# A change to a kernel

A Trainium2 kernel in raw Bass. Each change is traced through the code before it is run; then its result is given, and at the end why.

## The inputs

From the reference program:

~~~python
D_MODEL = 1024
BATCH = 1
SEQ = 256
DEPTH = 1
DEC_BATCH = 8
DEC_SEQ = 1
PAST_LEN = 2048
PAGE_SIZE = 128
D_RNN = D_MODEL
RNN_HEADS = 16
RNN_BLOCK = D_RNN // RNN_HEADS
CONV_W = 4
RG_C = 8.0
SSD_EXPAND = 2
D_INNER = SSD_EXPAND * D_MODEL
SSD_HEAD_DIM = 64
SSD_HEADS = D_INNER // SSD_HEAD_DIM
SSD_GROUPS = 4
HEADS_PER_GROUP = SSD_HEADS // SSD_GROUPS
D_STATE = 128
SSD_CONV_DIM = D_INNER + 2 * SSD_GROUPS * D_STATE
CHUNK = 128
N_EXPERTS = 32
TOP_K = 4
D_EXPERT = D_MODEL
SWIGLU_LIMIT = 7.0
SWIGLU_ALPHA = 1.702
EXPERT_BLOCK = 128
EPS = 1e-6
IN_SPLITS = (D_RNN,
             2 * D_RNN,
             2 * D_RNN + D_INNER,
             2 * D_RNN + D_INNER + SSD_CONV_DIM,
             2 * D_RNN + D_INNER + SSD_CONV_DIM + SSD_HEADS,
             2 * D_RNN + D_INNER + SSD_CONV_DIM + SSD_HEADS + D_MODEL)
N_IN = IN_SPLITS[-1] + D_MODEL
kernel_name = 'hybrid_rglru_ssd_moe_step'
~~~

The reference program's inputs, by name, type and shape:

~~~text
x_prompt: float32 [1, 256, 1024]
x_sample: float32 [8, 1, 1024]
state_lru_conv: float32 [1, 8, 3, 1024]
state_lru_h: float32 [1, 8, 1024]
state_ssd_conv: float32 [1, 8, 3, 3072]
state_ssd: float32 [1, 8, 32, 64, 128]
norm_mix: float32 [1, 1024]
w_in: float32 [1, 1024, 9248]
conv_lru_w: float32 [1, 4, 1024]
conv_lru_b: float32 [1, 1024]
w_rg: float32 [1, 16, 64, 64]
b_rg: float32 [1, 16, 64]
w_ig: float32 [1, 16, 64, 64]
b_ig: float32 [1, 16, 64]
lam: float32 [1, 1024]
w_proj_a: float32 [1, 1024, 1024]
conv_ssd_w: float32 [1, 4, 3072]
conv_ssd_b: float32 [1, 3072]
dt_bias: float32 [1, 32]
a_log: float32 [1, 32]
d_skip: float32 [1, 32]
ssd_norm: float32 [1, 2048]
w_proj_b: float32 [1, 2048, 1024]
w_out: float32 [1, 1024, 1024]
norm_ffn: float32 [1, 1024]
w_router: float32 [1, 1024, 32]
b_router: float32 [1, 32]
w_gate_up: float32 [1, 32, 1024, 2048]
b_gate_up: float32 [1, 32, 2048]
w_down: float32 [1, 32, 1024, 1024]
b_down: float32 [1, 32, 1024]
norm_final: float32 [1024]
~~~

## The kernel

This version passes the check below. Parts that the changes do not touch are left out, as marked.

~~~python
from contextlib import ExitStack
import concourse.bass as bass
from concourse import mybir
from concourse.alu_op_type import AluOpType as ALU
ACT = mybir.ActivationFunctionType
F32 = mybir.dt.float32
U32 = mybir.dt.uint32
I32 = mybir.dt.int32
AXX = mybir.AxisListType.X
P = 128
D = 1024
KT = D // P
TP = 256
TS = 8
NT = TP + TS
# ... lines 16 to 22 left out
E, TOPK, SLOTS = 32, 4, 64
MAXP = -(-NT // SLOTS)
EPS = 1e-6
# ... lines 26 to 28 left out
NCONV = 32
GATE, Z, GA, GB, NPLAIN = 0, 8, 24, 32, 40
# ... lines 31 to 36 left out
BIG = 4 * SLOT
HALF = BIG // 2
# ... lines 39 to 46 left out
def build(nc, a):
    with ExitStack() as ctx:
        def sb(name, shape, dt=F32):
            return ctx.enter_context(nc.sbuf_tensor(name, shape, dt))
        def sem(name):
            return ctx.enter_context(nc.semaphore(name))
        ring = sb("ring", [P, NSLOT * SLOT])
        pc_t = sb("plain_conv", [P, (NPLAIN + NCONV) * NT])
        plain_t, conv_t = pc_t[:, 0:NPLAIN * NT], pc_t[:, NPLAIN * NT:(NPLAIN + NCONV) * NT]
        xT_t = sb("xT", [P, KT * NT])
        exn_t = sb("exn", [P, SLOT + KT * NT])
        ex_t, xnT_t = exn_t[:, 0:SLOT], exn_t[:, SLOT:SLOT + KT * NT]
        ident = sb("ident", [P, P])
        ones = sb("ones", [P, P])
        before = sb("before", [P, P])
# ... lines 62 to 71 left out
        xT, xnT = (v[:, :].rearrange("p (k n) -> p k n", n=NT) for v in (xT_t, xnT_t))
# ... lines 73 to 130 left out
        bc = [v.rearrange("p (b w n) -> p b w n", b=4, w=2) for v in (conv_t[:, BT * NT:BT * NT + 1024], arena(7168, 1024))]
# ... lines 132 to 136 left out
        u_tok = [exn_t[:, D * t:D * t + D] for t in range(2)]
# ... lines 138 to 148 left out
        xt = plain_t[:, 0:D].rearrange("p (k s) -> p k s", k=KT)
        ht_last = plain_t[:, 0:512].rearrange("p (c s) -> p c s", c=4)
        y_out = plain_t[:, D:2 * D]
        bias_rows = plain_t[:, D:2 * D]
        n_final = conv_t[:, 0:D]
# ... lines 154 to 159 stand in the diff
                size = 1
                for n in shape:
                    size *= n
# ... lines 163 to 172 left out
        scratch = scratch_in(plain_t[:, 2 * D:LOW], LOW - 2 * D)
        one_of = scratch(E + 2)
        slot_of = scratch(3, E + 2)
        top = scratch(3, 8)
        scratch = scratch_in(conv_t[:, BIG:NCONV * NT], NCONV * NT - BIG)
        mark, gates_e = scratch(3, E), scratch(3, E)
        most, passes_f, passes = scratch(1), scratch(1), scratch(1).bitcast(I32)
        scratch = scratch_in(exn_t[:, 4096:4160], 64)
        steps_f, rstd_u, gate_sum, ssq_p = scratch(MAXP), scratch(3), scratch(3), scratch(3)
        ssq, ssq_h = scratch(3), scratch(3, 2)
        pg = rstd_t[:, 0:3 * P].rearrange("p (t w s) -> p t w s", t=3, w=2)
        pgt = rstd_t[:, 3 * P:3 * P + NT]
# ... lines 185 to 187 left out
        eps_col = small[:, 712:713]
        y_rms = rstd[:, 0, :]
        ROWS = (P, P, TS)
# ... lines 191 to 194 left out
        ps = [ctx.enter_context(nc.psum_tensor(f"bank{i}", [P, 512], F32)) for i in range(8)]
# ... lines 196 to 208 left out
        index = {name: n for n, (name, _) in enumerate(uses)}
        assert len(index) == len(uses)
        nth = {name: sum(w == who for _, w in uses[:index[name]]) for name, who in uses}
        def bank(name):
            return ps[2 + index[name] % 6]
        filled, emptied = sem("psum_filled"), {"v": sem("psum_emptied_by_dve"), "s": sem("psum_emptied_by_act")}
        def open_bank(name):
            if index[name] >= 6:
                prev, who = uses[index[name] - 6]
                nc.tensor.wait_ge(emptied[who], nth[prev] + 1)
            return bank(name)
        def take_bank(eng, name):
            eng.wait_ge(filled, index[name] + 1)
            return bank(name)
        names = """a_ready y_half y_half_copied left_scaled out_left ac_stored acc2_emptied acc_emptied acc_ready bc_stored bias_loaded router_set branch_gated down_bias_loaded cdec_exp
            cdec_ready comb_emptied comb_filled conv_done conv_step da_exp dec_exp dec_in diag_ready
            dskip_loaded dskip_spread dt_exp dt_z ex_set fin_filled final_loaded fs_stored0 fs_stored1
            g1_ready ga_ready gated_ready gates_exp gates_in gates_loaded gates_set copy_ready u1_ready h_ready
            ha_ready heads_loaded hist_loaded hist_stored hl_stored ht_filled ht_ready ident_set lam_abs lam_exp
# ... lines 228 to 234 stand in the diff
        st_loaded, st_stored = [sem(f"st_loaded{i}") for i in range(4)], [sem(f"st_stored{i}") for i in range(4)]
        place = [(2, 1), (0, 1), (1, 1), (0, 2), (2, 2), (3, 1), (1, 2), (0, 3)]
        m_spread, c_spread = [sem(f"m_spread{i}") for i in range(2)], [sem(f"c_spread{i}") for i in range(2)]
        x_loaded = [sem(f"x_loaded{t}") for t in range(3)]
        bc_landed = [sem(f"bc_landed{i}") for i in range(2)]
        p_comb = [ps[6], ps[7], ps[4], ps[5]]
        p_u = [[ps[2], ps[6]], [ps[3], ps[7]], [ps[4], ps[5]]]
# ... lines 242 to 248 stand in the diff
        unit_landed = [sem(f"unit_landed{i}") for i in range(PLACES)]
        half_landed = [sem(f"half_landed{i}") for i in range(PLACES)]
        columns_landed = [sem(f"columns_landed{i}") for i in range(2)]
# ... lines 252 to 259 left out
        def mm(out, w, x, start, stop):
            return nc.tensor.matmul(out, w, x, start=start, stop=stop)
        block = ctx.enter_context(nc.Block())
        @block.sync
        def _(sp):
# ... lines 265 to 312 left out
            def load_columns(j, c, n, h, landed):
                dst = unit[n][:, HALF:BIG].rearrange("p (s n) -> p s n", s=4)
                sp.dma_start(dst[:, :, 512 * h:512 * h + 512], unit_of(j, c)[:, 4:8, 512 * h:512 * h + 512]).then_inc(landed, 16)
            for w, k in ((a["w_proj_a"], KT), (a["w_proj_b"], 2 * KT), (a["w_out"], KT)):
                width = SLOT // k
                wv = w[0].rearrange("(k p) c -> p k c", p=P)
                for c in range(D // width):
# ... lines 320 to 325 left out
                    if k == 2 * KT and c == 4:
                        sp.wait_ge(S["ysum_ready"], GROUPS + 1)
                        sp.wait_ge(S["yz_ready"], GROUPS + 1)
                        sp.wait_ge(filled, index["gb3"] + 1)
# ... lines 330 to 342 left out
            def load_pair(p, m, q, first=0, split=(), final=False):
# ... lines 344 to 358 left out
                if final:
# ... lines 360 to 362 left out
            def load_pairs(p):
# ... lines 364 to 370 left out
                load_pair(p, PAIRS // PLACES, 0, final=True)
            load_pairs(0)
            sp.wait_ge(S["passes_ready"], 1)
            n_passes = sp.value_load(passes[TS - 1:TS, 0:1], min_val=1, max_val=MAXP)
            with sp.If(n_passes > 1):
                with sp.Fori(1, n_passes) as p:
# ... lines 377 to 380 left out
                    load_half(0, 3, 3, 1, half_landed[3])
                    for h in range(2):
                        load_half(0, 4, 4, h, half_landed[4] if h else unit_landed[4])
# ... lines 384 to 395 stand in the diff
            nc.gpsimd.memset(ones[:, :], 1.0)
            link(nc.gpsimd.memset(ident[:, :], 0.0))
            nc.gpsimd.affine_select(out=ident[:, :], in_=ident[:, :], compare_op=ALU.not_equal, fill=1.0,
                                    base=0, pattern=[[-1, P]], channel_multiplier=1).then_inc(S["ident_set"], 1)
            nc.gpsimd.memset(cmask[:, :], 0.0)
            link(nc.gpsimd.memset(before[:, :], 1.0))
            nc.gpsimd.affine_select(out=cmask[:, :], in_=cmask[:, :], compare_op=ALU.is_ge, fill=NEG,
                                    base=0, pattern=[[1, P]], channel_multiplier=-1)
            nc.gpsimd.affine_select(out=before[:, :], in_=before[:, :], compare_op=ALU.is_gt, fill=0.0,
# ... lines 405 to 407 left out
            nc.gpsimd.iota(e_no[:, :], pattern=[[1, E]], base=0, channel_multiplier=0,
# ... lines 409 to 420 left out
            def outer_product(i):
                nc.gpsimd.tensor_tensor(outer[0], bc[0][:, i, 0].unsqueeze(1).to_broadcast([P, 16, NS]),
                                        x_s[:, :, i].unsqueeze(2).to_broadcast([P, 16, NS]), ALU.mult).then_inc(S["outer_ready"], 1)
            pool.wait_ge(S["diag_ready"], 1)
            nc.gpsimd.dma_start(ac_dram[:, :], acT[:, 0:TP]).then_inc(S["ac_stored"], 16)
            pool.wait_ge(S["silu_done"], 2)
            nc.gpsimd.dma_start(x_dram.rearrange("(t q) b -> q t b", q=P), conv[:, XS:XS + 16, TP:NT]).then_inc(S["xs_out"], 16)
            pool.wait_ge(S["xs_out"], 16)
            nc.gpsimd.dma_start(x_s, x_dram.rearrange("(r l) b -> r l b", r=P)).then_inc(S["xs_back"], 16)
            def spread(dst, c, g, landed):
                nc.gpsimd.dma_start(dst, ac_dram[HPG * g:HPG * g + HPG, CHUNK * c:CHUNK * c + CHUNK].unsqueeze(0)
                                    .to_broadcast([P, HPG, CHUNK])).then_inc(landed, 16)
            def load_bc(half):
                for g in range(GROUPS):
                    src = bc_dram[4 * half:4 * half + 4, :].rearrange("b (w g n) -> g b w n", w=2, g=GROUPS)[g]
                    nc.gpsimd.dma_start(bc[half][32 * g:32 * g + 32], src.unsqueeze(0).to_broadcast([32, 4, 2, NS])).then_inc(bc_landed[half], 16)
            def spread_m(i):
                spread(m_dec[i % 2], i // GROUPS, i % GROUPS, m_spread[i % 2])
# ... lines 439 to 441 left out
            pool.wait_ge(filled, index["ho"] + 1)
            pool.wait_ge(S["conv_done"], 2)
            spread_m(0)
            pool.wait_ge(S["bc_stored"], 16)
            load_bc(0)
            pool.wait_ge(S["smp_ready"], 1)
            pool.wait_ge(bc_landed[0], 64)
# ... lines 449 to 461 stand in the diff
                pool.wait_ge(filled, index[f"y{(i - 2) // GROUPS}{(i - 2) % GROUPS}"] + 1)
                spread_m(i)
                if i == 3:
# ... lines 465 to 475 left out
            pool.wait_ge(filled, index["y13"] + 1)
# ... lines 477 to 490 left out
            for t in range(2):
                pool.wait_ge(S["left_scaled"], t + 1)
                pool.wait_ge(S["rstd_ready"], 4 + t)
                nc.gpsimd.tensor_scalar(rows_out[t][:, 0:512], rows_out[t][:, 0:512], ssq[:, t:t + 1], None, ALU.mult).then_inc(S["out_left"], 1)
        @block.scalar
        def _(act):
# ... lines 497 to 508 left out
            nc.scalar.activation(x_sq[1], x_rows[:, 1, :], ACT.Square, accum_out=ssq0[:, 1:2]).then_inc(S["sq0_ready"], 1)
            def take_x(ks):
                for k in ks:
                    b = take_bank(act, f"x{k}")
                    nc.scalar.copy(xT[:, k, :], b[:, 0:NT]).then_inc(emptied["s"], 1)
            take_x(range(2))
            act.wait_ge(S["x_var"], 1)
            nc.scalar.activation(rms0, rms0, ACT.Sqrt).then_inc(S["rms_ready"], 1)
            take_x(range(2, KT))
            def take_tiles(first, end):
                for t in range(first, end):
                    act.wait_ge(S["acc_ready"], t + 1)
                    if t < NCONV:
                        nc.scalar.copy(cin[:, t, HIST:HIST + TP], ps[t % 2][:, 0:TP])
                        nc.scalar.copy(cin[:, t, S_IN:S_IN + TS], ps[t % 2][:, TP:NT]).then_inc(S["acc_emptied"], 1)
                    elif t < NCONV + NPLAIN:
                        to = t - NCONV if t < 56 else (t - 56 + GB if t < 64 else t - 64 + GA)
                        nc.scalar.copy(plain[:, to, :], ps[t % 2][:, 0:NT]).then_inc(S["acc_emptied"], 1)
                    else:
                        nc.scalar.copy(xnT[:, t - NCONV - NPLAIN, :], ps[t % 2][:, 0:NT]).then_inc(S["acc_emptied"], 1)
            take_tiles(0, 4)
            act.wait_ge(S["lam_abs"], 1)
            nc.scalar.activation(lt[1], lt[1], ACT.Exp, scale=-1.0).then_inc(S["lam_exp"], 1)
# ... lines 532 to 535 left out
            nc.scalar.activation(dtw[1], dtw[1], ACT.Exp, scale=-1.0).then_inc(S["dt_exp"], 1)
# ... lines 537 to 545 left out
            nc.scalar.copy(ho_cols.rearrange("p q r t -> p q t r"),
                           cin[:, :, TP:TP + HIST + TS].rearrange("p (q t) r -> p q t r", q=4)).then_inc(S["copy_ready"], 1)
            act.wait_ge(S["silu_done"], 3)
            nc.scalar.copy(bc_cols.rearrange("p b t -> p t b"), conv[:, BT:BT + 2 * GROUPS, TP:NT]).then_inc(S["copy_ready"], 1)
# ... lines 550 to 576 left out
            for t in range(KT):
                b = take_bank(act, f"rg{t}")
                nc.scalar.activation(lru[0][:, t, :], b[:, 0:NT], ACT.Sigmoid, bias=b_rg[:, t:t + 1]).then_inc(emptied["s"], 1)
                b = take_bank(act, f"ig{t}")
                nc.scalar.activation(lru[1][:, t, :], b[:, 0:NT], ACT.Sigmoid, bias=b_ig[:, t:t + 1]).then_inc(emptied["s"], 1)
# ... lines 582 to 598 left out
            for h in range(2):
                half = lru[0][:, 4 * h:4 * h + 4, :]
                nc.scalar.activation(half, half, ACT.Sqrt).then_inc(S["sqrt_done"], 1)
# ... lines 602 to 605 left out
            nc.scalar.copy(hl_cols.rearrange("p r t -> p t r"), conv[:, LX:LX + KT, TP - 1:NT]).then_inc(S["copy_ready"], 1)
# ... lines 607 to 654 left out
            act.wait_ge(filled, index["y13"] + 1)
# ... lines 656 to 671 left out
            def square_gated(tiles, cols, n):
                act.wait_ge(S["yz_ready"], n)
                nc.scalar.activation(plain[:, Z + tiles[0]:Z + tiles[1], cols], yT[:, tiles[0]:tiles[1], cols], ACT.Square).then_inc(S["ysq_ready"], 1)
# ... lines 675 to 683 left out
            nc.scalar.activation(y_rms, b[:, 0:NT], ACT.Sqrt, bias=eps_col, scale=4.0 / 2048).then_inc(emptied["s"], 1)
# ... lines 685 to 688 left out
            act.dma_start(b_router, a["b_router"].to_broadcast([P, E])).then_inc(S["router_loaded"], 16)
            for n in range(4):
                act.dma_start(bias_rows[E * n:E * n + E, :], a["b_gate_up"][0][:, D * (n % 2):D * (n % 2) + D]).then_inc(S["bias_loaded"], 16)
# ... lines 692 to 695 left out
            act.wait_ge(S["router_set"], 1)
            act.dma_start(y_out[0:E, :], a["b_down"][0]).then_inc(S["down_bias_loaded"], 16)
            def square_u(t, h):
                act.wait_ge(S["u_filled"], 3 * h + t + 1)
                nc.scalar.activation(u_junk[t][h][0:ROWS[t], :], p_u[t][h][0:ROWS[t], :], ACT.Square,
                                     accum_out=ssq_h[0:ROWS[t], t, h:h + 1]).then_inc(S["usq_ready"], 1)
            def root_u(t):
                act.wait_ge(S["part_ready"], t + 1)
                act.wait_ge(S["usq_ready"], 4 + t)
                nc.scalar.activation(ssq[0:ROWS[t], t:t + 1], ssq_h[0:ROWS[t], t, 1:2], ACT.Sqrt, bias=ssq_p[0:ROWS[t], t:t + 1],
                                     scale=1.0 / D).then_inc(S["urms_ready"], 1)
# ... lines 707 to 711 left out
            for h in range(2):
                for t, n in enumerate(ROWS):
                    act.wait_ge(S["rstd_ready"], t + 1)
                    scaled = u_tok[t][0:n, 512 * h:512 * h + 512] if t < 2 else us[32 * h:32 * h + n, :]
                    nc.scalar.activation(scaled.rearrange("n (s p) -> n s p", s=4),
                                         p_u[t][h][0:n, :].rearrange("n (p s) -> n s p", s=4), ACT.Copy,
                                         scale=rstd_u[0:n, t:t + 1]).then_inc(S["u_taken"], 1)
# ... lines 719 to 723 left out
            def squash(m, gate):
                act.wait_ge(S["g1_ready"], m + 1)
                nc.scalar.activation(h_act, gate, ACT.Sigmoid, scale=1.702).then_inc(S["sg_ready"], 1)
# ... lines 727 to 735 left out
            act.wait_ge(S["comb_emptied"], 2)
            act.wait_ge(S["down_bias_loaded"], 16)
            nc.scalar.copy(y_out[:, 0:1], y_out[:, 0:1]).then_inc(S["y_copied"], 1)
            act.wait_ge(S["passes_ready"], 1)
            n_passes = act.value_load(passes[TS - 1:TS, 0:1], min_val=1, max_val=MAXP)
            def take_pair(p, j, final=False, first=False):
                i = PAIRS * p + j
                if first:
                    with act.If(p < 1):
                        act.wait_ge(S["pg_filled"], 1)
                        nc.scalar.copy(pgt[0:E, :], p_pg[0:E, 0:NT]).then_inc(S["pgt_ready"], 1)
# ... lines 747 to 749 left out
                nc.scalar.copy(pgt, p_pg[:, 0:NT]).then_inc(S["pgt_ready"], 1)
                squash(2 * i + 1, g_last if final else p_gu[1][0][:, :])
                if final:
                    take_hidden(2 * i + 1, ht_last, p_ht_last)
                    nc.scalar.activation(rstd_u[:, 0:1], ones[:, 0:1], ACT.Sqrt)
                    act.wait_ge(S["y_half"], p + 1)
                    nc.scalar.copy(y_out[:, 0:512], p_y_last[0][:, :]).then_inc(S["y_half_copied"], 1)
                    return
                def take_y(x):
                    act.wait_ge(S["w_used"], 2 * UNITS * i + 10 + 2 * x)
                    for h in range(2):
                        ins = nc.scalar.copy(y_out[SLOTS * x:SLOTS * x + SLOTS, 512 * h:512 * h + 512], p_y[x][SLOTS * h:SLOTS * h + SLOTS, :])
# ... lines 762 to 767 left out
            with act.Fori(0, n_passes) as p:
# ... lines 769 to 772 left out
                    take_pair(p, j)
                with act.Fori(0, (PAIRS - 4) // 4) as q:
                    for n in range(4):
# ... lines 776 to 800 stand in the diff
            def turn(out, src, k):
                return nc.tensor.transpose(out, src, ident[0:k, 0:k])
            def keep_clock(n):
                for _ in range(n):
                    mm(ps[1][:, 0:P], ident[:, :], ident[:, :], True, True)
# ... lines 806 to 808 left out
            def turn_x(ks):
                for k in ks:
                    b = open_bank(f"x{k}")
                    for t, n in enumerate(ROWS):
                        ins = turn(b[:, P * t:P * t + n], x_rows[0:n, t, P * k:P * k + P], n)
                    ins.then_inc(filled, 1)
# ... lines 815 to 818 left out
            turn(b[:, 128:224], rows_b[0:96, :], 96).then_inc(filled, 1)
            turn_x((4, 5))
            b = open_bank("rs0")
            for t, n in enumerate(ROWS):
                pe.wait_ge(S["x_diag"], t + 1)
                ins = mm(b[:, P * t:P * t + n], ones[0:n, :], x_diag[0:n, t, 0:n], True, True)
            ins.then_inc(filled, 1)
# ... lines 826 to 850 left out
            for n in range(8):
# ... lines 852 to 855 left out
                if n % 4 == 3:
                    ins.then_inc(filled, 1)
# ... lines 858 to 860 left out
            turn(b[:, 64:80], rows_c[0:16, :], 16).then_inc(filled, 1)
# ... lines 862 to 868 left out
            ins.then_inc(filled, 1)
# ... lines 870 to 874 left out
            mm(b[:, 128:192], ones[0:HEADS, :], diag, True, True).then_inc(filled, 1)
# ... lines 876 to 880 left out
            ins.then_inc(filled, 1)
            pe.wait_ge(S["silu_done"], 3)
            for c in range(2):
                for g in range(GROUPS):
# ... lines 885 to 887 left out
                    ins.then_inc(filled, 1)
            for c in range(2):
# ... lines 890 to 892 left out
                ins.then_inc(filled, 1)
            for c in range(2):
# ... lines 895 to 898 left out
                ins.then_inc(filled, 1)
# ... lines 900 to 903 left out
            mm(b[:, TS:2 * TS], w, acT[:, TP:NT], True, True).then_inc(filled, 1)
            b = open_bank("bc")
            turn(b[0:TS * 2 * GROUPS, 0:NS], bc_cols.rearrange("p b t -> p (b t)"), P).then_inc(filled, 1)
# ... lines 907 to 909 left out
            def lru_gates(ts):
                for t in ts:
                    for w, n in enumerate(("rg", "ig")):
# ... lines 913 to 916 left out
                        ins.then_inc(filled, 1)
# ... lines 918 to 922 left out
            for g in range(GROUPS):
# ... lines 924 to 926 left out
                mm(b[:, :], b_tok[:, 0, g, :], xw[g % 2][:, 0].rearrange("p h q -> p (h q)"), True, True).then_inc(filled, 1)
# ... lines 928 to 932 left out
                ins.then_inc(filled, 1)
            pe.wait_ge(S["copy_ready"], 5)
            b = open_bank("hl")
            turn(b[0:KT * (1 + TS), 0:P], hl_cols.rearrange("p r t -> p (r t)"), P).then_inc(filled, 1)
            def ssd(c):
                for g in range(GROUPS):
# ... lines 939 to 950 left out
                    ins.then_inc(filled, 1)
# ... lines 952 to 979 left out
            ins.then_inc(filled, 1)
            project(9, KT, lambda k: plain[:, GATE + k, :], 0, 5, 7)
            pe.wait_ge(S["yr_ready"], 1)
            for g in range(GROUPS):
                b = open_bank(f"gb{g}")
                mm(b[:, 0:NT], ones[32 * g:32 * g + 1, :], y_rms[32 * g:32 * g + 1, :], True, True).then_inc(filled, 1)
# ... lines 986 to 998 left out
            def keep_busy(bank, n):
                for _ in range(n):
                    mm(bank[:, P:P + MAXP * SLOTS], ident[:, :], slot_no[:, 0:MAXP * SLOTS], True, True)
            pe.wait_ge(emptied["s"], sum(w == "s" for _, w in uses))
            pe.wait_ge(emptied["v"], sum(w == "v" for _, w in uses))
            for t in range(KT):
                project(12, KT, lambda k: plain[:, GA + k, :], 16, t, t + 1, ready=lambda k: (S["merged_ready"], k + 1))
                if t == 5:
                    pe.wait_ge(S["acc2_emptied"], KT + 4)
                    pe.wait_ge(S["router_set"], 2)
# ... lines 1009 to 1016 left out
            logits_of(range(4, KT)).then_inc(S["parts_filled"], 1)
            turn_u(1, 1, [3])
            pe.wait_ge(S["parts_taken"], 1)
            for t, n in enumerate(ROWS):
                ins = mm(p_logits[0:n, E * t:E * t + E], parts[:, P * t:P * t + n], one_of[:, 0:E], True, True)
            ins.then_inc(S["logits_filled"], 1)
            turn_u(2, 1, range(4))
            keep_busy(p_rank0, 2)
            pe.wait_ge(S["mark_ready"], 1)
            mm(p_rank0[:, 0:E], before[:, :], mark[:, 0, :], True, True).then_inc(S["rank0_filled"], 1)
# ... lines 1027 to 1033 stand in the diff
            mm(p_rank12[0:TS, E:2 * E], before[0:TS, 0:TS], mark[0:TS, 2, :], False, True).then_inc(S["rank12_filled"], 1)
            def gather(bank, ks, ts=range(3), ends=None):
                ends = ks[-1] if ends is None else ends
                for t in ts:
                    for k in ks:
                        out = bank[:, P * (k % 4):P * (k % 4) + P]
                        if t < 2:
                            ins = mm(out, u_tok[t][:, P * k:P * k + P], pick[:, t].rearrange("p w s -> p (w s)"), t == 0 and k == ks[0], False)
                        else:
                            rows = slice(32 * (k // 4), 32 * (k // 4) + TS)
                            ins = mm(out, us[rows, P * (k % 4):P * (k % 4) + P], pick[rows, t].rearrange("p w s -> p (w s)"), False, k == ends)
# ... lines 1045 to 1055 left out
            for t in range(3):
                pe.wait_ge(S["pick0_ready"], t + 1)
# ... lines 1058 to 1061 left out
            n_passes = pe.value_load(passes[TS - 1:TS, 0:1], min_val=1, max_val=MAXP)
            pe.wait_ge(S["bias_loaded"], 80)
            pe.wait_ge(S["u_taken"], 6)
            def turn_hidden(m, bank=p_ht):
                pe.wait_ge(S["ha_ready"], m + 1)
                cols = h_act.rearrange("p (q t) -> p t q", t=4)
                for c in range(4):
                    ins = turn(bank[:, P * c:P * c + P], cols[:, c, :], P)
                ins.then_inc(S["ht_filled"], 1)
            def combine(i, c):
                if c == 0 or c >= 4:
# ... lines 1073 to 1084 stand in the diff
                    n = (q + c) % PLACES
                    pe.wait_ge(unit_landed[n], 16 * (LAPS[n] * p + UNITS * m + q + (q + c) // PLACES + 1))
                    return unit[n]
                def half_arrived(slot, nth):
                    pe.wait_ge(half_landed[slot], 16 * (HALVES[slot] * p + nth))
                def second_half(c):
# ... lines 1091 to 1093 left out
                    if final and c == 3:
                        half_arrived(3, HALVES[3])
                def bias(x):
                    for n in range(4):
                        ins = mm(p_gu[x][n % 2][SLOTS * (n // 2):SLOTS * (n // 2) + SLOTS, :],
                           pick_e[E * n:E * n + E, x, :], e_bias[E * n:E * n + E, :], not (first and x == 0), False)
                    return ins
                def gate_up(x, k):
# ... lines 1102 to 1105 left out
                    cols = w[:, 2 * D * row:2 * D * row + 2 * D].rearrange("p (b q g t) -> p b g q t", b=2, g=2, t=4)
                    for n in range(4):
                        ins = mm(p_gu[x][n // 2][SLOTS * (n % 2):SLOTS * (n % 2) + SLOTS, :].rearrange("s (q t) -> s q t", t=4),
# ... lines 1109 to 1131 left out
                def columns_of(half):
                    def landed_of(x):
                        pe.wait_ge(columns_landed[half], 32 * p + 32)
# ... lines 1135 to 1141 left out
                pe.wait_ge(S["pick_e_ready"], i + 1)
                if first:
                    pe.wait_ge(S["early_taken"], p + 1)
                else:
                    pe.wait_ge(S["xt_left"], i + 1)
                    pe.wait_ge(S["xt_right"], i + 1)
                    bias(0)
                for k in range(KT):
                    if first and k == 2:
                        pe.wait_ge(S["xt_left"], i + 1)
                    if first and k == 4:
                        bias(0)
# ... lines 1154 to 1157 left out
                    if first and k == 3:
                        with pe.If(p < 1):
                            pe.wait_ge(S["gates_set"], 3)
                            for t, n in enumerate(ROWS):
                                ins = turn(p_pg[0:E, P * t:P * t + n], gates_e[0:n, t, :], n)
# ... lines 1163 to 1172 stand in the diff
                for k in range(KT):
                    gate_up(1, k)
                    if first and k == 3:
                        combine_all()
                    if k == (4 if first else 3):
                        pe.wait_ge(S["comb_emptied"], KT * i + KT + 2)
                        turn_hidden(2 * i)
                        pe.wait_ge(S["pg_ready"], i + 1)
                        for t, n in enumerate(ROWS):
# ... lines 1182 to 1184 left out
                if not final:
                    if first:
                        down(0, range(6))
                        turn_hidden(2 * i + 1)
# ... lines 1189 to 1191 left out
                    else:
# ... lines 1193 to 1195 left out
                        turn_hidden(2 * i + 1)
                    gather(p_xt[1], RIGHT, range(2))
                    gather_samples(p_xt)
# ... lines 1199 to 1221 stand in the diff
                    pe.wait_ge(S["pick_ready"], PAIRS * p)
                    pe.wait_ge(S["y_copied"], PAIRS * p + 1)
                    gather(p_early, range(2)).then_inc(S["early_filled"], 1)
                    gather_second()
                pair(p, 0, 0, first=True)
                for q in range(1, PLACES):
                    pair(p, 0, q)
                with pe.Fori(1, PAIRS // PLACES) as m:
# ... lines 1230 to 1235 stand in the diff
            V = nc.vector
            def done(name, ins):
                ins.then_inc(S[name], 1)
            V.memset(cin[:, :, 0:HIST], 0.0)
            done("ssq0_set", V.memset(ssq0, 1.0))
            V.memset(eps_col, EPS)
# ... lines 1242 to 1248 left out
            done("x_var", V.tensor_scalar(rms0, ssq0, 1.0 / D, EPS, ALU.mult, ALU.add))
            dve.wait_ge(S["rms_ready"], 1)
            link(V.reciprocal(rms0, rms0))
            for t in range(3):
                done("x_diag", V.tensor_scalar(x_diag[:, t, :], ident[:, :], rms0[:, t:t + 1], None, ALU.mult))
# ... lines 1254 to 1300 left out
            def convolve(t):
                dve.wait_ge(S["acc_emptied"], t + 1)
                o = conv[:, t, 0:TP]
                V.tensor_scalar(o, cin[:, t, 0:TP], cvec[:, 0, t:t + 1], cvec[:, 4, t:t + 1], ALU.mult, ALU.add).then_inc(S["conv_step"], 1)
# ... lines 1305 to 1362 left out
            dve.wait_ge(filled, index["ho"] + 1)
            for c in range(2):
                for g in range(GROUPS):
                    b = take_bank(dve, f"xs{c}{g}")
                    hs = slice(HPG * g, HPG * g + HPG)
                    V.tensor_tensor(xd[:, c, hs, :], b[:, :].rearrange("p (h q) -> p h q", q=HD),
                                    tok[:, c, hs].unsqueeze(2).to_broadcast([P, HPG, HD]), ALU.mult).then_inc(emptied["v"], 1)
# ... lines 1370 to 1393 left out
            for h in range(2):
                dve.wait_ge(S["sqrt_done"], h + 1)
                half = lru[0][:, 4 * h:4 * h + 4, :]
# ... lines 1397 to 1402 left out
            def weigh(g):
                hs = slice(HPG * g, HPG * g + HPG)
                if g > 1:
                    dve.wait_ge(filled, index[f"fs{g - 2}"] + 1)
# ... lines 1407 to 1493 left out
            for t in range(KT):
                dve.wait_ge(S["acc_ready"], 80 + t + 1)
                V.tensor_tensor(plain[:, GB + t, :], plain[:, GB + t, :], ps[t % 2][:, 0:NT], ALU.mult).then_inc(S["acc2_emptied"], 1)
# ... lines 1497 to 1515 left out
                done("pick_e_ready", V.tensor_copy(pick_e, one_of[:, bass.ds(2 * j, 2)].unsqueeze(2).to_broadcast([P, 2, SLOTS])))
# ... lines 1517 to 1525 left out
            done("router_set", V.tensor_tensor(w_router, w_router, n_ffn.unsqueeze(2).to_broadcast([P, KT, E]), ALU.mult))
# ... lines 1527 to 1534 left out
            for t in range(KT):
                dve.wait_ge(S["acc_ready"], 88 + t + 1)
                V.tensor_tensor(xT[:, t, :], xT[:, t, :], ps[t % 2][:, 0:NT], ALU.add).then_inc(S["acc2_emptied"], 1)
                if t == KT - 2:
                    for w, n in enumerate(ROWS):
                        dve.wait_ge(S["usq_ready"], w + 1)
                        done("part_ready", V.tensor_scalar(ssq_p[0:n, w:w + 1], ssq_h[0:n, w, 0:1], 1.0 / D, EPS, ALU.mult, ALU.add))
            def token_logits(t):
                n = ROWS[t]
                dve.wait_ge(S["urms_ready"], t + 1)
                done("rstd_ready", V.reciprocal(rstd_u[0:n, t:t + 1], ssq[0:n, t:t + 1]))
                dve.wait_ge(S["rstd_ready"], t + 1)
# ... lines 1547 to 1558 left out
                done("pick0_ready", V.tensor_tensor(pick[:, t], slot_no[:, 0:SLOTS].unsqueeze(1).to_broadcast([P, 2, SLOTS]),
                                                    slot_of[:, t, 0:2].unsqueeze(2).to_broadcast([P, 2, SLOTS]), ALU.is_equal))
            dve.wait_ge(S["parts_filled"], 1)
            done("parts_taken", V.tensor_copy(parts, p_parts[:, 0:NT]))
# ... lines 1563 to 1601 left out
                done("comb_emptied", V.tensor_tensor(xT[:, c, :], xT[:, c, :], p_comb[c % 4][:, 0:NT], ALU.add))
            def swiglu(i, x, last=False):
# ... lines 1604 to 1607 left out
                V.tensor_scalar(u_last if last else up, up, 7.0, -7.0, ALU.min, ALU.max).then_inc(S["u1_ready"], 1)
                dve.wait_ge(S["g1_ready"], m + 1)
                dve.wait_ge(S["u1_ready"], m + 1)
# ... lines 1611 to 1620 left out
            n_passes = dve.value_load(passes[TS - 1:TS, 0:1], min_val=1, max_val=MAXP)
            with dve.Fori(0, n_passes) as p:
                def work(j, final=False, first=False):
                    i = PAIRS * p + j
                    dve.wait_ge(S["pg_filled"], i + 1)
                    done("pg_ready", V.tensor_tensor(pg, pick, gates_e[:, :, bass.ds(2 * j, 2)].unsqueeze(3).to_broadcast([P, 3, 2, SLOTS]), ALU.mult))
                    dve.wait_ge(S["xt_filled"], 2 * i + 2)
                    dve.wait_ge(S["pg_ready"], i + 1)
                    pick_tokens(p + 1 if final else p, 0 if final else j + 1)
                    if first:
                        swiglu(i, 0)
                    for c in range(KT):
                        accumulate(i, c)
                    if not first:
                        swiglu(i, 0)
                    swiglu(i, 1, final)
                    pick_experts(0 if final else j + 1)
                    if final:
                        dve.wait_ge(S["w_used"], 2 * UNITS * i + 2 * UNITS)
                        done("y_copied", V.tensor_copy(y_out[:, 512:D], p_y_last[1][:, :]))
                        return
                    take_left(i + 1, p_xt[0])
# ... lines 1643 to 1646 left out
                for j in range(1, 3):
                    work(j)
                with dve.Fori(0, (PAIRS - 4) // 4) as q:
# ... lines 1650 to 1669 stand in the diff
        'w_gate_up', 'b_gate_up', 'w_down', 'b_down', 'norm_final']
_CONV = 3072
_OUTS = [(1, TP, D), (TS, 1, D), (1, 1, HIST, D), (1, 1, D), (1, 1, HIST, _CONV), (1, 1, HEADS, HD, NS),
         (1, TS, HIST, D), (1, TS, D), (1, TS, HIST, _CONV), (1, TS, HEADS, HD, NS)]
def kernel(**inputs):
# ... lines 1675 to 1684 left out
    for i, shape in enumerate(_OUTS):
# ... lines 1686 to 1689 left out
~~~

## The check

Each version is built for the chip and then run in the instruction-level simulator with its race detector on. The run must end, and the outputs must be finite and agree with the reference within bounds. A version can fail by a data race, a semaphore race, a deadlock, NaN or inf, wrong values, a read of memory that it has not written, or a refusal by the build. The simulator fills memory that was never written with NaN and refuses most reads of bytes that still belong to an earlier tile. The race detector takes semaphore waits and drains, with what follows from them, as order. Queue order serves between TensorE's matmuls and transposes, except in the row-tile case below; on another engine it does not order a compute instruction's write after an earlier compute instruction's read, whatever the distance. It also counts as data races, when nothing orders them, two engines on one PSUM bank and 32-partition quadrant, reads included; two matmuls from different row tiles of one tiling mode into one bank and quadrant; and two Pool instructions in which different Q7 cores both read or both write the same 16 partitions, the cores being counted from each operand's start partition. A wait on an engine's compute instruction covers its earlier compute instructions. Most reads of SBUF or PSUM bytes last written under another tensor's name are refused, padding included.

## Change 1, to the kernel above

~~~diff
--- before.py
+++ after.py
@@ -154,6 +154,9 @@
         squares = conv_t[:, D:4 * D].rearrange("p (t d) -> p t d", t=3)
         g_last, u_last = conv_t[:, D:D + 512], conv_t[:, D + 512:2 * D]
         rows_out = [u_tok[0], u_tok[1], plain_t[:, 0:D]]
+        QUARTER = D // 4
+        n_final_s, rows_s, squares_s = [conv_t[:, 4 * D + QUARTER * n:4 * D + QUARTER * n + QUARTER] for n in range(3)]
+        same_row = before
         def scratch_in(view, end):
             at = [0]
             def scratch(*shape):
@@ -228,7 +231,7 @@
             m_ready mark_ready merged_ready out_ready outer_ready passes_ready pg_filled pg_ready pgt_ready
             pick_e_ready pick_ready rms_ready router_loaded sg_ready silu_done smp_ready sqrt_done
             sq0_ready ssq0_set st_done u_ready u_filled u_taken usq_ready part_ready urms_ready rstd_ready second_used ug_ready vec_loaded vec_set w_used wdec_exp wdec_in logits_filled rank0_filled rank12_filled early_filled early_taken
-            pick0_ready last_left parts_filled parts_taken
+            pick0_ready total_filled parts_filled parts_taken
             x_var x_diag xs_back xs_out xn_ready xt_filled xt_left xt_right xw_ready y_copied y_final y_step y_stored ys_back ys_out
             ysq_ready ysum_ready ypair_ready yr_ready yz_ready z_silu""".split()
         S = {name: sem(name) for name in names}
@@ -242,7 +245,7 @@
         u_junk = [[v[:, 512 * h:512 * h + 512] for h in range(2)] for v in rows_out]
         p_parts, p_logits, p_rank0, p_rank12, p_early = ps[5], ps[0], ps[1], ps[2], ps[0]
         p_first, p_xt, p_y, p_ht, p_pg = ps[3:5], ps[0:2], ps[4:6], ps[6], ps[7]
-        p_rows = [ps[4:6], [ps[7], ps[2]], [ps[3], ps[6]]]
+        p_rows, p_sample, p_total = [ps[4:6], [ps[7], ps[2]]], ps[3], ps[6]
         p_y_last, p_ht_last = ps[0:2], ps[1]
         p_gu = [ps[0:2], ps[2:4]]
         landed = [sem(f"stream_landed{i}") for i in range(4)]
@@ -384,12 +387,17 @@
                     load_pairs(p)
             sp.wait_ge(S["second_used"], n_passes)
             sp.dma_start(n_final, a["norm_final"].rearrange("(o d) -> o d", o=1).to_broadcast([P, D])).then_inc(S["final_loaded"], 16)
-            for t in range(3):
+            for g in range(4):
+                sp.dma_start(n_final_s[32 * g:32 * g + TS, :], a["norm_final"][QUARTER * g:QUARTER * g + QUARTER].rearrange("(o d) -> o d", o=1)
+                             .to_broadcast([TS, QUARTER])).then_inc(S["final_loaded"], 16)
+            for t in range(2):
                 sp.wait_ge(S["out_ready"], t + 1)
-                sp.wait_ge(*((S["out_left"], t + 1) if t < 2 else (S["last_left"], 1)))
-                dst = a["out_1"][:, 0, :] if t == 2 else a["out_0"][0, P * t:P * t + P, :]
-                sp.dma_start(dst, rows_out[t][0:ROWS[t], :]).then_inc(S["y_stored"], 16)
-            sp.wait_ge(S["y_stored"], 48)
+                sp.wait_ge(S["out_left"], t + 1)
+                sp.dma_start(a["out_0"][0, P * t:P * t + P, :], rows_out[t]).then_inc(S["y_stored"], 16)
+            sp.wait_ge(S["out_ready"], 3)
+            for g in range(4):
+                sp.dma_start(a["out_1"][:, 0, QUARTER * g:QUARTER * g + QUARTER], rows_s[32 * g:32 * g + TS, :]).then_inc(S["y_stored"], 16)
+            sp.wait_ge(S["y_stored"], 96)
         @block.gpsimd
         def _(pool):
             link = linker(pool, pool_step)
@@ -449,13 +457,12 @@
             outer_product(0)
             pool.wait_ge(filled, index["ig7"] + 1)
             load_state(0)
+            pool.wait_ge(filled, index["fs2"] + 1)
+            spread_m(1)
             pool.wait_ge(filled, index["hl"] + 1)
             pool.wait_ge(S["gated_ready"], 1)
             load_state(1)
             spread_c(0)
-            pool.wait_ge(filled, index["fs2"] + 1)
-            spread_m(1)
-            pool.wait_ge(filled, index["fs3"] + 1)
             spread_c(1)
             store_state(0)
             for i in range(2, 2 * GROUPS):
@@ -776,25 +783,24 @@
                         take_pair(p, 4 * q + 3 + n)
                 take_pair(p, PAIRS - 1, final=True)
             def square_rows(t, h):
-                n = ROWS[t]
-                act.wait_ge(S["fin_filled"], 6 * n_passes + (3 * h + t))
-                nc.scalar.activation(squares[0:n, t, 512 * h:512 * h + 512], p_rows[t][h][0:n, :],
-                                     ACT.Square, accum_out=ssq_h[0:n, t, h:h + 1]).then_inc(S["usq_ready"], 1)
+                act.wait_ge(S["fin_filled"], 5 * n_passes + 3 * h + t)
+                nc.scalar.activation(squares[:, t, 512 * h:512 * h + 512], p_rows[t][h][:, :],
+                                     ACT.Square, accum_out=ssq_h[:, t, h:h + 1]).then_inc(S["usq_ready"], 1)
             def root_rows(t):
-                n = ROWS[t]
                 act.wait_ge(S["part_ready"], 4 + t)
                 act.wait_ge(S["usq_ready"], 10 + t)
-                nc.scalar.activation(ssq[0:n, t:t + 1], ssq_h[0:n, t, 1:2], ACT.Sqrt, bias=ssq_p[0:n, t:t + 1],
+                nc.scalar.activation(ssq[:, t:t + 1], ssq_h[:, t, 1:2], ACT.Sqrt, bias=ssq_p[:, t:t + 1],
                                      scale=1.0 / D).then_inc(S["urms_ready"], 1)
-            for t in range(3):
+            for t in range(2):
                 square_rows(t, 0)
-            for t in range(3):
+            act.wait_ge(S["fin_filled"], 5 * n_passes + 2)
+            nc.scalar.activation(squares_s[0:96 + TS, :], p_sample[0:96 + TS, 0:QUARTER], ACT.Square,
+                                 accum_out=ssq_h[0:96 + TS, 2, 0:1]).then_inc(S["usq_ready"], 1)
+            for t in range(2):
                 square_rows(t, 1)
                 root_rows(t)
-            act.wait_ge(S["rstd_ready"], 6)
-            act.wait_ge(S["left_scaled"], 3)
-            nc.scalar.activation(rows_out[2][0:TS, 0:512], rows_out[2][0:TS, 0:512], ACT.Copy,
-                                 scale=ssq[0:TS, 2:3]).then_inc(S["last_left"], 1)
+            act.wait_ge(S["total_filled"], 1)
+            nc.scalar.activation(ssq[:, 2:3], p_total[:, 0:1], ACT.Sqrt, bias=eps_col, scale=1.0 / D).then_inc(S["urms_ready"], 1)
         @block.tensor
         def _(pe):
             pe.wait_ge(S["ident_set"], 1)
@@ -1027,7 +1033,7 @@
             pe.wait_ge(S["u_taken"], 2)
             keep_busy(p_first[0], 2)
             pe.wait_ge(S["mark_ready"], 2)
-            mm(p_rank12[:, 0:E], ones[:, :], mark[:, 0, :], True, False).then_inc(S["fin_filled"], 5)
+            mm(p_rank12[:, 0:E], ones[:, :], mark[:, 0, :], True, False).then_inc(S["fin_filled"], 4)
             mm(p_rank12[:, 0:E], before[:, :], mark[:, 1, :], False, True)
             mm(p_rank12[0:TS, E:2 * E], ones[:, 0:TS], mark[:, 0, :], True, False)
             mm(p_rank12[0:TS, E:2 * E], ones[:, 0:TS], mark[:, 1, :], False, False)
@@ -1073,12 +1079,18 @@
                     pe.wait_ge(S["comb_emptied"], KT * i + (c - 1 if c else 2))
                 mm(p_comb[c % 4][:, 0:NT], y_out[:, P * c:P * c + P], pgt, True, True).then_inc(S["comb_filled"], 1)
             def turn_rest(t, h):
-                n = ROWS[t]
                 for c in range(4):
-                    mm(p_rows[t][h][0:n, P * c:P * c + P], xT[:, 4 * h + c, P * t:P * t + n], ident[:, :], c == 0, False)
+                    mm(p_rows[t][h][:, P * c:P * c + P], xT[:, 4 * h + c, P * t:P * t + P], ident[:, :], c == 0, False)
+            def turn_samples():
+                for c in range(2):
+                    for g in range(4):
+                        mm(p_sample[32 * g:32 * g + TS, P * c:P * c + P], xT[:, 2 * g + c, TP:NT], ident[:, :], c == 0, False)
             def add_last(t, h):
-                n = ROWS[t]
-                mm(p_rows[t][h][0:n, :], pgt[:, P * t:P * t + n], y_out[:, 512 * h:512 * h + 512], False, True).then_inc(S["fin_filled"], 1)
+                mm(p_rows[t][h][:, :], pgt[:, P * t:P * t + P], y_out[:, 512 * h:512 * h + 512], False, True).then_inc(S["fin_filled"], 1)
+            def add_samples():
+                for g in range(4):
+                    ins = mm(p_sample[32 * g:32 * g + TS, 0:QUARTER], pgt[:, TP:NT], y_out[:, QUARTER * g:QUARTER * g + QUARTER], False, True)
+                ins.then_inc(S["fin_filled"], 1)
             def pair(p, m, q, final=False, first=False):
                 i = PAIRS * p + PLACES * m + q
                 def arrived(c):
@@ -1163,10 +1175,6 @@
                             ins.then_inc(S["pg_filled"], 1)
                     if k == 3 and not first:
                         combine_all()
-                if final:
-                    pe.wait_ge(S["comb_emptied"], KT * i + KT + 2)
-                    for half in range(2):
-                        turn_rest(0, half)
                 ins = bias(1)
                 if final:
                     ins.then_inc(S["second_used"], 1)
@@ -1199,23 +1207,25 @@
                     pe.wait_ge(S["ht_ready"], 2 * i + 2)
                     down(1, range(KT))
                     return
+                for half in range(2):
+                    turn_rest(0, half)
                 pe.wait_ge(S["pgt_ready"], i + 2)
                 turn_rest(1, 0)
+                turn_hidden(2 * i + 1, p_ht_last)
                 pe.wait_ge(S["g1_ready"], 2 * i + 2)
                 turn_rest(1, 1)
                 pe.wait_ge(S["u1_ready"], 2 * i + 2)
-                turn_rest(2, 0)
-                turn_hidden(2 * i + 1, p_ht_last)
-                turn_rest(2, 1)
+                turn_samples()
                 pe.wait_ge(S["ht_ready"], 2 * i + 2)
                 down_both(range(4), range(2), lambda x: arrived(4 + x))
                 down_both(range(4, KT), [0], columns_of(0)).then_inc(S["y_half"], 1)
                 down_both(range(4, KT), [1], columns_of(1)).then_inc(S["w_used"], 4)
                 pe.wait_ge(S["y_half_copied"], p + 1)
-                for t in range(3):
+                for t in range(2):
                     add_last(t, 0)
                 pe.wait_ge(S["y_copied"], i + 2)
-                for t in range(3):
+                add_samples()
+                for t in range(2):
                     add_last(t, 1)
             with pe.Fori(0, n_passes) as p:
                 with pe.If(p > 0):
@@ -1230,6 +1240,11 @@
                     for q in range(PLACES):
                         pair(p, m, q)
                 pair(p, PAIRS // PLACES, 0, final=True)
+            pe.wait_ge(S["router_set"], 3)
+            pe.wait_ge(S["usq_ready"], 9)
+            for g in range(4):
+                ins = mm(p_total[:, 0:1], same_row[32 * g:32 * g + TS, :], ssq_h[32 * g:32 * g + TS, 2, 0:1], g == 0, g == 3)
+            ins.then_inc(S["total_filled"], 1)
         @block.vector
         def _(dve):
             link = linker(dve, dve_step)
@@ -1650,20 +1665,23 @@
                     for n in range(4):
                         work(4 * q + 3 + n)
                 work(PAIRS - 1, True)
-            def scale_rows(n_done, t):
-                n = ROWS[t]
-                dve.wait_ge(S["urms_ready"], 4 + n_done)
-                done("rstd_ready", V.reciprocal(ssq[0:n, t:t + 1], ssq[0:n, t:t + 1]))
-                dve.wait_ge(S["rstd_ready"], 4 + n_done)
-                done("out_ready", V.scalar_tensor_tensor(out=rows_out[t][0:n, 512:D], in0=p_rows[t][1][0:n, :], scalar=ssq[0:n, t:t + 1],
-                                                         in1=n_final[0:n, 512:D], op0=ALU.mult, op1=ALU.mult))
-            dve.wait_ge(S["final_loaded"], 16)
-            for t, n in enumerate(ROWS):
+            def scale_rows(t):
+                dve.wait_ge(S["urms_ready"], 4 + t)
+                done("rstd_ready", V.reciprocal(ssq[:, t:t + 1], ssq[:, t:t + 1]))
+                dve.wait_ge(S["rstd_ready"], 4 + t)
+            done("router_set", V.tensor_copy(same_row.rearrange("p (g e) -> p g e", g=4), one_of[:, 0:E].unsqueeze(1).to_broadcast([P, 4, E])))
+            dve.wait_ge(S["final_loaded"], 80)
+            for t in range(2):
                 dve.wait_ge(S["usq_ready"], 7 + t)
-                done("part_ready", V.tensor_scalar(ssq_p[0:n, t:t + 1], ssq_h[0:n, t, 0:1], 1.0 / D, EPS, ALU.mult, ALU.add))
-                done("left_scaled", V.tensor_tensor(rows_out[t][0:n, 0:512], p_rows[t][0][0:n, :], n_final[0:n, 0:512], ALU.mult))
-            for t in range(3):
-                scale_rows(t, t)
+                done("part_ready", V.tensor_scalar(ssq_p[:, t:t + 1], ssq_h[:, t, 0:1], 1.0 / D, EPS, ALU.mult, ALU.add))
+                done("left_scaled", V.tensor_tensor(rows_out[t][:, 0:512], p_rows[t][0][:, :], n_final[:, 0:512], ALU.mult))
+            for t in range(2):
+                scale_rows(t)
+                done("out_ready", V.scalar_tensor_tensor(out=rows_out[t][:, 512:D], in0=p_rows[t][1][:, :], scalar=ssq[:, t:t + 1],
+                                                         in1=n_final[:, 512:D], op0=ALU.mult, op1=ALU.mult))
+            scale_rows(2)
+            done("out_ready", V.scalar_tensor_tensor(out=rows_s[0:96 + TS, :], in0=p_sample[0:96 + TS, 0:QUARTER], scalar=ssq[0:96 + TS, 2:3],
+                                                     in1=n_final_s[0:96 + TS, :], op0=ALU.mult, op1=ALU.mult))
 _INS = ['x_prompt', 'x_sample', 'state_lru_conv', 'state_lru_h', 'state_ssd_conv', 'state_ssd', 'norm_mix', 'w_in',
         'conv_lru_w', 'conv_lru_b', 'w_rg', 'b_rg', 'w_ig', 'b_ig', 'lam', 'w_proj_a', 'conv_ssd_w', 'conv_ssd_b',
         'dt_bias', 'a_log', 'd_skip', 'ssd_norm', 'w_proj_b', 'w_out', 'norm_ffn', 'w_router', 'b_router',
~~~

### Trace

1. Hunks in order.
 - Views: `n_final_s`, `rows_s`, `squares_s`, 256 columns each from `conv_t` column 4096; `same_row = before`.
 - Names: `last_left` goes, `total_filled` comes.
 - Banks: `p_rows` keeps ps[4], ps[5], ps[7], ps[2]; `p_sample` = ps[3], `p_total` = ps[6].
 - SP: four extra norm loads on `final_loaded`, four stores for `out_1`, total 96.
 - Pool: `spread_m(1)` moves up, the `fs3` wait goes.
 - ACT: squares for t<2, one sample square over 0:104, a root from `p_total`.
 - PE: seed increment 5 becomes 4; `turn_samples`, `add_samples`; `turn_rest(0, ...)` and `turn_hidden` move; four matmuls into `p_total` after the loop.
 - DVE: `same_row` copy with a `router_set` increment, `scale_rows` recut, sample output on 0:104.

2. Does `fin_filled` still match? The seed is 4. A pass adds two `add_last(t, 0)`, one `add_samples`, two `add_last(t, 1)`: five. For n passes the last pass starts at 4 + 5(n-1) = 5n - 1, so its increments reach 5n, 5n+1, 5n+2, 5n+3, 5n+4. ACT waits 5n + t, 5n+2, then 5n+3+t. With n=1: 5, 6, 7, 8, 9. All match.

3. `usq_ready`: six from the earlier norm, then t=0 gives 7, t=1 gives 8, samples 9, second halves 10 and 11. DVE waits 7+t, PE waits 9, `root_rows` waits 10+t. Closed. `urms_ready` continues to 4, 5, 6, and `scale_rows(2)` waits 6; `rstd_ready` likewise. `y_stored`: 2 + 4 stores of 16 give 96. `final_loaded`: 16 + 64 = 80.

4. Is ps[3] free for `turn_samples`? It is `p_gu[1][1]`. `u1_ready >= 2i+2` stands just before, and the last `V.tensor_scalar(u_last ...)` is the read that moves `up` out. Each quadrant g has its own start at c == 0, clearing bank 3 in quadrant g only; c == 1 uses columns 128:256. Every operand spans 128 rows, so no row tile is involved. `add_samples` accumulates on columns 0:256 of the same quadrants, whose bits are set.

5. The sample square reads partitions 0:104 while only 8 per quadrant are new. Partitions 8:32 hold what `bias(1)` and `gate_up(1, ...)` left there under the same bank name, so they are written and finite. The stale sums land in unused rows of `ssq_h`, since PE reads only `32 * g:32 * g + TS`.

6. The moved `turn_rest(0, half)` lost its own `comb_emptied` wait. In the final pair `first` is False, so at k == 3 of the second loop `pe.wait_ge(S["comb_emptied"], KT * i + KT + 2)` runs before it. That covers both the DVE reads of ps[4:6] and its last writes of `xT`. Closed.

7. Can the earlier `turn_hidden(2 * i + 1, p_ht_last)` deadlock? It waits `ha_ready`, produced by DVE and ACT from gate and up, which are already in ps[2:4]; neither waits on `turn_rest`. ps[1] was the x=0 up bank, consumed before the x=1 work on DVE. Closed.

8. Pool: `fs3` is filled before `hl` on PE, so `filled >= index["hl"] + 1` covers the removed wait. `spread_m(1)` no longer follows `gated_ready`; where `m_dec[1]` lies is in left-out lines, so that stays open. The placement of `n_final_s` past column 4096 while down weights may still be in use also depends on left-out lines.

9. The matrix `same_row`: `before` gets `one_of[:, 0:E]` four times. The use of `one_of` in `pick_e` and in `p_logits` (summing four parts) points to a one at e = p mod 32. Then output row m gets the sum over g of the partials at 32g + (m mod 32), which is the wanted total. Rows with m mod 32 of 8 or more get zero, and `bias=eps_col` keeps the root nonzero. `router_set` waited as 1 and 2 earlier now reaches 3 for this copy.

10. The new matmuls: `mm(p_total[:, 0:1], same_row[32 * g:32 * g + TS, :], ssq_h[32 * g:32 * g + TS, 2, 0:1], g == 0, g == 3)`.
 - g=0: rows 0:8, row tile 0, output ps[6] partitions 0:128.
 - g=1: rows 32:40, row tile 32, same output.
 - g=2: rows 64:72, row tile 64, same output.
 - g=3: rows 96:104, row tile 96, same output.
 All four use a 32-row tile and 128 output columns of the array, so one tiling mode. Every one writes bank 6 in all four quadrants, in fact the same column.

11. Does something order them? Between the four there is no wait; only the last carries `total_filled`. The waits on `router_set` and `usq_ready` stand before g=0. Queue order does not serve across row tiles. The Trainium skill's PSUM page states that two TensorE writes from different row tiles of one tiling mode into one bank × quadrant collide, with silently wrong sums at 1-2 columns; here there is exactly one column.

12. Is this an accepted pattern elsewhere? `bias` uses row tiles 32n but sends n=0 and n=2 to one bank at partitions 0:64 and 64:128, and n=1, n=3 to the other bank: quadrants stay disjoint. `gb{g}` puts each row tile in its own bank. The sample part of `gather` keeps one 8-row tile per bank in the printed calls. `p_logits` uses full 128-row operands. The new accumulation is the one that puts several row tiles into one bank and quadrant.

13. Weighing: the counters, the bank reuse and the moved waits close. The four `p_total` matmuls are unordered on every schedule, since nothing data-dependent guards them. The two open placements in step 8 would, if bad, be races as well. The forecast is a data race on bank 6 between the row-tiled matmuls after the pass loop.

Verdict before the run: it fails with a data race (chance of passing: 5 in 100).

### Result

The version failed with a data race.

~~~text
PsumBankConflict: PSUM bank conflict (core 0): PE WRITE(bank6) and the earlier PE WRITE(bank6) both use PSUM bank 6, partitions 0-31, and nothing orders them: the earlier instruction is PE instruction #3559 and engine PE is only synchronized with PE instructions through #3556. PSUM collision: two Tensor Engine matmuls from different row tiles (stationary operands at SBUF partitions 0 and 32, tiling mode 32x128) write the same PSUM bank quadrant (partitions 0-127 and 0-127) without ordering. The PE array runs different row tiles of one tiling mode concurrently; on trn2 this is NRT error 1004 (PSUM_COLLISION) at 4 or more fp32 columns per matmul and silently wrong sums at 1-2 columns.
Prior Instruction I-6105 :  PE Matmult wait:S[usq_ready]>=9 out=[dt.float32@bank6_set:[[512, 128], [1, 1]]] in=[dt.float32@exn_set+4117:[[4160, 8], [1, 1]], dt.float32@before_set:[[128, 8], [1, 128]]] start_tensor_calc=True stop_tensor_calc=False tile_size=(32, 128) tile_position=(0, 0) 
Current Instruction I-6106 :  PE Matmult out=[dt.float32@bank6_set:[[512, 128], [1, 1]]] in=[dt.float32@exn_set+137237:[[4160, 8], [1, 1]], dt.float32@before_set+4096:[[128, 8], [1, 128]]] start_tensor_calc=False stop_tensor_calc=False tile_size=(32, 128) tile_position=(32, 0) 
~~~

## Trying a fix

Steps 10 and 11 found it: I-6105 is the `g` = 0 matmul and I-6106 the `g` = 1 one, both writing bank6, with PE synchronized only through #3556. Each later matmul needs a wait on its predecessor, and ACT must then wait for all four.

~~~diff
--- before.py
+++ after.py
@@ -800,5 +800,5 @@
                 square_rows(t, 1)
                 root_rows(t)
-            act.wait_ge(S["total_filled"], 1)
+            act.wait_ge(S["total_filled"], 4)
             nc.scalar.activation(ssq[:, 2:3], p_total[:, 0:1], ACT.Sqrt, bias=eps_col, scale=1.0 / D).then_inc(S["urms_ready"], 1)
         @block.tensor
@@ -1244,6 +1244,7 @@
             pe.wait_ge(S["usq_ready"], 9)
             for g in range(4):
-                ins = mm(p_total[:, 0:1], same_row[32 * g:32 * g + TS, :], ssq_h[32 * g:32 * g + TS, 2, 0:1], g == 0, g == 3)
-            ins.then_inc(S["total_filled"], 1)
+                if g:
+                    pe.wait_ge(S["total_filled"], g)
+                mm(p_total[:, 0:1], same_row[32 * g:32 * g + TS, :], ssq_h[32 * g:32 * g + TS, 2, 0:1], g == 0, g == 3).then_inc(S["total_filled"], 1)
         @block.vector
         def _(dve):
~~~

Each matmul now increments `total_filled`, and the next waits for that completion, so no two row tiles write bank 6 unordered. The count reaches 4, which ACT awaits; an increment not counted by a wait follows that wait on PE. Only the eight wanted rows per quadrant enter, so stale sums stay out. The open placements of step 8 could still hide a second race, though the Pool moves and norm loads look sound in the printed lines. Chance of passing: 83 in 100.

The patched version passed the check.

The run confirms that the three waits end the conflict, while the ACT wait for four keeps the read of bank 6 after the last matmul; the patched version was not run on a chip. It cures the fault and keeps the whole change, giving up only the overlap of the four row tiles. The forecast's "look sound in the printed lines" partly guesses at left-out lines, since where `m_dec[1]` lies is not printed. The pass bears on the simulator alone.

## Why change 1 failed

The deciding rule is that different row tiles of one tiling mode must not write one PSUM bank and quadrant unordered; the check, the message and the Trainium skill's PSUM page all state it. Before the change the sample square was summed along each row by `accum_out`, so the final norm needed no sum across quadrants. A chip would be harmed too: that page and the message give silently wrong sums at 1-2 columns, and these matmuls write one.

The trace in hindsight. The forecast before the first run was right, and steps 10 and 11 decided it. Step 12 says that `gb{g}` puts each row tile "in its own bank", which rests partly on the left-out `uses` list, and its remark on `gather` reaches only printed calls. Step 9 inferred the contents of `one_of` from its uses. Step 8 left two placements open, `m_dec[1]` and the area from column 4096 of `conv_t`; the patched version leaves both as they are and passes, so the check finds no fault there. No second fault showed.

To carry over. When a change adds matmuls from different row tiles of one tiling mode, check whether any two of them write one PSUM bank and quadrant; if they do, a wait or an explicit drain must order them, because TensorE queue order does not cover different row tiles.
